# A change to a kernel

A Trainium2 kernel in Tile. Each change is traced through the code before it is run; then its result is given, and at the end why.

## The inputs

From the reference program:

~~~python
D_MODEL = 1024
BATCH = 1
SEQ = 1024
DEPTH = 1
DEC_BATCH = 1
DEC_SEQ = 64
PAST_LEN = 128
CHUNK = 64
HEAD_DIM = 64
H_A = 8
H_B = 8
H_IDX = 8
D_IDX = 64
ROT_DIM = HEAD_DIM // 4
ROPE_THETA = 500000.0
TOPK_MAX = 256
BAND_CHUNKS = 8
BAND_ROWS = BAND_CHUNKS * CHUNK
REL_CLIP = 128
D_FF = 4 * D_MODEL
Q_BLOCK = 128
EPS = 1e-6
ATTN_SCALE = HEAD_DIM ** -0.5
W_A = H_A * HEAD_DIM
W_B = H_B * HEAD_DIM
SPLITS = [W_A, W_A, W_A, H_IDX * D_IDX, D_IDX, H_IDX, W_B, W_B, W_B, D_MODEL, D_MODEL]
SPLIT_POINTS = [sum(SPLITS[:i + 1]) for i in range(len(SPLITS) - 1)]
D_IN = sum(SPLITS)
kernel_name = 'hybrid_streaming_dsa_chunkband_step'
_drawn_inputs = setup_inputs
def setup_inputs(seed: int = 0) -> dict:
    key = jax.random.key(seed)
    ks = jax.random.split(key, 24)
    f32 = jnp.float32
    def nrm(k, shape, scale=1.0):
        return jax.random.normal(k, shape, f32) * scale
    def gain(k, n):
        return 1.0 + 0.01 * jax.random.normal(k, (DEPTH, n), f32)
    rows_b = min(BAND_ROWS, PAST_LEN)
    return {
        'x_prompt': nrm(ks[0], (BATCH, SEQ, D_MODEL)),
        'x_sample': nrm(ks[1], (DEC_BATCH, DEC_SEQ, D_MODEL)),
        'cache_k_a': nrm(ks[2], (DEPTH, DEC_BATCH, PAST_LEN, H_A, HEAD_DIM)),
        'cache_v_a': nrm(ks[3], (DEPTH, DEC_BATCH, PAST_LEN, H_A, HEAD_DIM)),
        'cache_k_idx': nrm(ks[4], (DEPTH, DEC_BATCH, PAST_LEN, D_IDX)),
        'cache_k_b': nrm(ks[5], (DEPTH, DEC_BATCH, rows_b, H_B, HEAD_DIM)),
        'cache_v_b': nrm(ks[6], (DEPTH, DEC_BATCH, rows_b, H_B, HEAD_DIM)),
        'norm_mix': gain(ks[7], D_MODEL),
        'w_in': nrm(ks[8], (DEPTH, D_MODEL, D_IN), D_MODEL ** -0.5),
        'qnorm_a': gain(ks[9], HEAD_DIM),
        'knorm_a': gain(ks[10], HEAD_DIM),
        'knorm_idx': gain(ks[11], D_IDX),
        'qnorm_b': gain(ks[12], HEAD_DIM),
        'knorm_b': gain(ks[13], HEAD_DIM),
        'rel_bias_b': nrm(ks[14], (DEPTH, 2 * REL_CLIP + 1, H_B), 0.5),
        'w_o_a': nrm(ks[15], (DEPTH, W_A, D_MODEL), W_A ** -0.5),
        'w_o_b': nrm(ks[16], (DEPTH, W_B, D_MODEL), W_B ** -0.5),
        'w_out': nrm(ks[17], (DEPTH, D_MODEL, D_MODEL), D_MODEL ** -0.5),
        'norm_ffn': gain(ks[18], D_MODEL),
        'w_up': nrm(ks[19], (DEPTH, D_MODEL, D_FF), D_MODEL ** -0.5),
        'w_down': nrm(ks[20], (DEPTH, D_FF, D_MODEL), D_FF ** -0.5),
    }
def setup_inputs(seed=0):
    import zlib
    import numpy as np
    out = dict(_drawn_inputs(seed))
    spreads = {}
    factors = {'qnorm_a': 8.0,
     'knorm_a': 5.103,
     'knorm_idx': 5.185,
     'qnorm_b': 8.0,
     'knorm_b': 5.616,
     'norm_ffn': 6.464}
    for name, (base, spread) in spreads.items():
        noise = np.random.default_rng([zlib.crc32(name.encode()), seed]).standard_normal(out[name].shape)
        drawn = base * np.exp(spread * noise) if base else spread * noise
        out[name] = __import__('jax').numpy.asarray(drawn.astype(out[name].dtype))
    for name, factor in factors.items():
        out[name] = (out[name] * factor).astype(out[name].dtype)
    return out
~~~

## The kernel

This version passes the check below. Parts that the changes do not touch are left out, as marked.

~~~python
from contextlib import ExitStack
import numpy as np
import concourse.bass as bass
import concourse.tile as tile
from concourse import mybir
from concourse.masks import make_identity
from concourse._compat import with_exitstack
F32 = mybir.dt.float32
F32R = mybir.dt.float32r
BF16 = mybir.dt.bfloat16
I32 = mybir.dt.int32
AF = mybir.ActivationFunctionType
ALU = mybir.AluOpType
AX = mybir.AxisListType
P = 128
D = 1024
KB = D // P
TP = 1024
TS = 64
T = TP + TS
NT = TP // P
H = 8
HD = 64
TOPK_P = 256
TOPK_S = 48
KEYS = TP + P + TS
# ... lines 27 to 33 stand in the diff
TAKEN = -3.0e38
HALF = T // 2
CHUNKS = [(0, 384), (384, 384), (768, 320)]
C_QA, C_KA, C_VA, C_QI, C_QB, C_KB, C_VB, C_G = 0, 512, 1024, 1536, 2120, 2632, 3144, 3656
@with_exitstack
def kernel_body(
    ctx: ExitStack,
    tc: tile.TileContext,
# ... lines 42 to 48 stand in the diff
    x_p, x_s, y_p, y_s = x_p[0], x_s[0], y_p[0], y_s[0]
    flat = lambda a: a[0, 0].rearrange("t h d -> t (h d)")
    cache_ka, cache_va, cache_kb, cache_vb = map(flat, (cache_ka, cache_va, cache_kb, cache_vb))
    o_ka, o_va, o_kb, o_vb, s_ka, s_va, s_kb, s_vb = map(
        flat, (o_ka, o_va, o_kb, o_vb, s_ka, s_va, s_kb, s_vb))
    cache_ki, o_ki, s_ki = cache_ki[0, 0], o_ki[0, 0], s_ki[0, 0]
    w_in, w_o_a, w_o_b, w_out, w_up, w_down = (w[0] for w in (w_in, w_o_a, w_o_b, w_out, w_up, w_down))
    banks = {}
    def psum_part(part, **tags):
        if part in banks:
            banks[part].close()
        banks[part] = ExitStack()
        pool = banks[part].enter_context(
            tc.tile_pool(name="psum" + part, bufs=1, space=bass.MemoryType.PSUM, reuse_waits="tile"))
# ... lines 63 to 69 left out
    def bank(tag, n=512):
        pool, bufs = banks[tag]
        return pool.tile([P, n], F32, tag=tag, name=tag, bufs=bufs)
    dram = ctx.enter_context(tc.tile_pool(name="dram", bufs=1, space=bass.MemoryType.DRAM))
    const = ctx.enter_context(tc.tile_pool(name="const", bufs=1))
# ... lines 75 to 82 left out
    def bcast(ap, n):
        return bass.AP(tensor=ap.tensor, offset=ap.offset, ap=[[0, P], [1, n]])
    def acc():
        return bank("acc")
    def ptile():
        return bank("pt")
    qT_dram = {m: [dram.tile([512, T], F32, name=f"qT_{m}{z}") for z in range(2)] for m in "ab"}
    kT_dram = {m: [dram.tile([512, KEYS], F32, name=f"kT_{m}{z}") for z in range(2)] for m in "ab"}
    v_dram = {m: dram.tile([KEYS, H, 2, HD], F32, name=f"v_{m}") for m in "ab"}
    o_dram = {m: dram.tile([512, T], F32, name=f"o_{m}") for m in "ab"}
    g_dram = dram.tile([2 * D, T], F32, name="g_dram")
    x1_dram = dram.tile([T, D], F32, name="x1_dram")
    xT_dram = [dram.tile([D, HALF], F32, name=f"xT{z}") for z in range(2)]
    h_dram = [dram.tile([8, P, HALF], F32, name=f"h{p}") for p in range(DFF // 256)]
    const.tile([P, 8], F32, name="shift_left")
    ident = const.tile([P, P], F32, name="ident")
    make_identity(nc, ident)
    eps = const.tile([P, 1], F32, name="eps")
    nc.vector.memset(eps, EPS)
# ... lines 102 to 117 stand in the diff
        nc.vector.scalar_tensor_tensor(rs, nt, 1.5, r0, op0=ALU.add, op1=ALU.mult)
        return t["rs"]
    def split(raw, hi, lo, lo_on_vector=False):
        copy(hi, raw)
        if lo_on_vector:
            last["lo"] = nc.vector.tensor_sub(lo, raw, hi)
        else:
            nc.gpsimd.tensor_sub(lo, raw, hi)
    def three(out, pairs, opens=True, closes=True, resumes=False):
        n = len(pairs)
        for i, ((sh, sl), (mh, ml)) in enumerate(pairs):
            nc.tensor.matmul(out, sh, mh, start=(opens and i == 0), stop=False, skip_group_check=resumes)
            nc.tensor.matmul(out, sh, ml, start=False, stop=False, skip_group_check=resumes)
            last = nc.tensor.matmul(out, sl, mh, start=False, stop=(closes and i == n - 1), skip_group_check=resumes)
        return last
    def two(out, triples):
        n = len(triples)
        for i, (s, mh, ml) in enumerate(triples):
            first = nc.tensor.matmul(out, s, mh, start=(i == 0), stop=False)
            nc.tensor.matmul(out, s, ml, start=False, stop=(i == n - 1))
        return first
    def rms_rows(pool, xt, rows, gain):
        xg = pool.tile([P, D], F32, tag="xg", name="xg", bufs=2)
        junk = pool.tile([P, D], mybir.dt.bfloat16, tag="junk", name="junk", bufs=1)
# ... lines 142 to 178 stand in the diff
        z = fw.tile([TS, 512], F32, tag="fold", name="fold", bufs=1)
        copy(hb[:, :n], ps[TS:P, :n])
        nc.vector.tensor_add(z[:, :n], ps[:TS, :n], hb[:, :n])
        return z, TS
    def apply_rope(v, i, rows, heads):
        tab = rope[:rows, i if i < NT else 1]
        a = fw.tile([P, 8, 16], F32, tag="ra", name="ra", bufs=2)
        b = fw.tile([P, 8, 16], F32, tag="rb", name="rb", bufs=2)
        bc = lambda t: t[:, None, :].to_broadcast([rows, heads, t.shape[-1]])
        nc.gpsimd.tensor_mul(a[:rows, :heads], v[:, :, 0:16], bc(tab[:, 0:16]))
        nc.gpsimd.tensor_mul(b[:rows, :heads, 0:8], v[:, :, 8:16], bc(tab[:, 16:24]))
        nc.gpsimd.tensor_mul(b[:rows, :heads, 8:16], v[:, :, 0:8], bc(tab[:, 24:32]))
# ... lines 191 to 197 stand in the diff
        xt = ixw.tile([P, D], F32, tag="xt", name="xt", bufs=3)
        if i < NT:
            last["x"] = nc.sync.dma_start(xt, x_p[i * P:(i + 1) * P])
        else:
            nc.sync.dma_start(xt[:TS], x_s)
        return xt
    def index_keys(kd, rows, c0):
        ps = ptile()
        nc.tensor.transpose(ps[:, :rows], kd[:rows].rearrange("p a d -> p (a d)"), ident[:rows, :rows])
        copy(kih[:, c0:c0 + rows], ps[:, :rows])
        nc.vector.tensor_sub(kil[:, c0:c0 + rows], ps[:, :rows], kih[:, c0:c0 + rows])
# ... lines 209 to 260 stand in the diff
        nc.sync.dma_start(o_ki[i * P:(i + 1) * P] if i < NT else s_ki, kd[:rows, 0, :])
        nc.gpsimd.tensor_copy(kd[:rows, 1, :], kd[:rows, 0, :])
# ... lines 263 to 273 stand in the diff
    def stage_queries(i):
        if i < 2:
            return
# ... lines 277 to 290 stand in the diff
            index_keys(kd, rows, TP + P)
        else:
            index_keys(kd, rows, i * P)
        if i < 2:
            return
        kd, qd, aw, sg = state.pop(i)
        qiT = ix.tile([P, H, P], F32R, tag="qiT", name="qiT", bufs=2)
        for j in range(2):
            ps = ptile()
            for q in range(4):
                nc.tensor.transpose(ps[:, q * rows:(q + 1) * rows],
                                    qd[:rows, 4 * j + q].rearrange("p a d -> p (a d)"), ident[:rows, :rows])
            v = ps[:, :4 * rows].rearrange("p (q r) -> p q r", q=4)
            dst = qiT[:, 4 * j:4 * j + 4, :rows]
            copy(dst, v)
            nc.vector.tensor_sub(dst[HD:P], v[HD:P], dst[HD:P])
        k0, n, wk = (0, P * (i + 1), work[i]) if i < NT else (TP, 192, work_s)
        for h in range(H):
            for c in range(0, n, 512):
                w = min(512, n - c)
                ps = bank("s")
                two(ps[:rows, :w], [(qiT[:, h, :rows], kih[:, k0 + c:k0 + c + w], kil[:, k0 + c:k0 + c + w])])
                r = ps
                nc.scalar.activation(r[:rows, :w], ps[:rows, :w], AF.Relu, scale=aw[:rows, h:h + 1])
                if h == 0:
                    nc.vector.tensor_scalar(wk[:rows, c:c + w], r[:rows, :w], sg[:rows, 0:1], None, op0=ALU.mult)
                else:
                    state["last"] = nc.vector.scalar_tensor_tensor(wk[:rows, c:c + w], r[:rows, :w], sg[:rows, h:h + 1],
                                                                   wk[:rows, c:c + w], op0=ALU.mult, op1=ALU.add)
            if h in between:
# ... lines 321 to 353 stand in the diff
    parted, behind = [], []
    def wide_acc():
        return bank("wide") if next(turn) else acc()
    def rows_to_dram(t, rows, dst, c0, gain=None):
        ps = ptile()
        for j in range(4):
            nc.tensor.transpose(ps[:, j * rows:(j + 1) * rows], t[:rows, j * P:(j + 1) * P], ident[:rows, :rows])
        v = ps[:, :4 * rows].rearrange("p (j r) -> p j r", j=4)
# ... lines 362 to 368 stand in the diff
            parted.append(nc.vector.scalar_tensor_tensor(lo[:, :, :rows], v, gain, hi[:, :, :rows],
                                                         op0=ALU.mult, op1=ALU.subtract).ins)
        for z, part in enumerate((hi, lo)):
            nc.sync.dma_start(dst[z][:, c0:c0 + rows].rearrange("(j p) t -> p j t", p=P), part.bitcast(F32)[:, :, :rows])
    def values_to_dram(t, rows, dst, r0):
        both = pj.tile([P, TP], F32R, tag="pair", name="pair", bufs=3).rearrange("p (h z d) -> p h z d", h=H, z=2)
        split(t[:rows].rearrange("p (h d) -> p h d", d=HD), both[:rows, :, 0], both[:rows, :, 1],
              lo_on_vector=dst is v_dram["a"])
        if dst is v_dram["a"]:
            parted.append(last["lo"].ins)
        nc.sync.dma_start(dst[r0:r0 + rows], both.bitcast(F32)[:rows])
    def keep(nm, t, rows, i):
        if nm[0] == "v":
            values_to_dram(t, rows, v_dram[nm[1]], i * P)
        else:
            rows_to_dram(t, rows, (qT_dram if nm[0] == "q" else kT_dram)[nm[1]], i * P, gain_qb if nm == "qb" else None)
    def project_heads():
        for nm, c0, gn, roped in (("vb", C_VB, None, False), ("kb", C_KB, "kb", False), ("qb", C_QB, "qb", False),
                                  ("ka", C_KA, "ka", True), ("va", C_VA, None, False), ("qa", C_QA, "qa", True)):
            ws = []
            for k in range(KB):
                raw = pj.tile([P, 512], F32, tag="wraw", name="wraw", bufs=2)
                nc.sync.dma_start(raw, w_in[k * P:(k + 1) * P, c0:c0 + 512])
                hi = pj.tile([P, 512], F32R, tag="whi", name="whi", bufs=11)
                lo = pj.tile([P, 512], F32R, tag="wlo", name="wlo", bufs=11)
                split(raw, hi, lo, lo_on_vector=nm in ("va", "qa") and k % 2 == 0)
                ws.append((hi, lo))
            for i in range(NT + 1):
# ... lines 397 to 409 stand in the diff
                    if gn != "qb":
                        nc.gpsimd.tensor_mul(tv, tv, gains[gn][:rows, None, :].to_broadcast([rows, 8, HD]))
                    if roped:
                        apply_rope(tv, i, rows, 8)
                if nm == "qa" and i == NT:
                    behind.append(lambda t=t, rows=rows: keep("qa", t, rows, NT))
# ... lines 416 to 421 left out
                keep(nm, t, rows, i if i < NT else NT + 1)
                if i == NT:
                    nc.sync.dma_start({"ka": s_ka, "va": s_va, "kb": s_kb, "vb": s_vb}[nm], t[:rows])
                elif nm[1] == "a":
                    nc.sync.dma_start((o_ka if nm == "ka" else o_va)[i * P:(i + 1) * P], t)
                elif i >= NT // 2:
                    nc.sync.dma_start((o_kb if nm == "kb" else o_vb)[(i - 4) * P:(i - 3) * P], t)
                yield
            if nm[0] != "q":
                t = pj.tile([P, 512], F32, tag="t", name="t", bufs=3)
# ... lines 432 to 437 stand in the diff
    masks = open_pool("masks")
    mask = {i: masks.tile([P, P * (i + 1)], BF16, name=f"mask{i}") for i in range(2, NT)}
    mask_s = masks.tile([TS, 192], BF16, name="mask_s")
    mask_below = masks.tile([P, 192], BF16, name="mask_below")
    nc.gpsimd.memset(mask_below[:TS], 0.0)
    diag = masks.tile([P, 256], BF16, name="diag")
    nc.gpsimd.memset(diag, 0.0)
    nc.gpsimd.memset(diag[:TS, 192:256], -BIG)
    gs = open_pool("gs")
    kv = open_pool("kv")
    def head_tiles(pool):
        return {nm: pool.tile([P, KEYS if nm[0] == "k" else T], F32R, tag=nm, name=nm, bufs=1)
                for nm in ("kh", "kl", "qT")} | {
            "vhl": pool.tile([P, 10, P], F32R, tag="vhl", name="vhl", bufs=1)}
    turned = {}
    def bias_tile(pool):
        if id(pool) not in turned:
            turned[id(pool)] = pool.tile([P, 640], F32, name="turned")
            nc.gpsimd.memset(turned[id(pool)][:TS, 0:HD], -BIG)
            nc.gpsimd.memset(turned[id(pool)][TS:P, 640 - HD:640], -BIG)
        return turned[id(pool)]
    tk = open_pool("tk", "right")
    psum_part("more", wide=4)
    for _ in heads:
# ... lines 462 to 464 left out
    def choose(vector, scalar):
        blocks = vector + scalar
        nb, nv = len(blocks), len(vector)
        small = lambda nm, dt=F32: tk.tile([P, nb], dt, name=nm)
# ... lines 469 to 471 left out
        def count(j, w, against, op):
            seen = tk.tile([P, TP], BF16, tag="seen", name="seen", bufs=2)
            nc.vector.tensor_scalar(seen[:, :w.shape[1]], w, against, 0.0, op0=op, op1=ALU.add,
                                    accum_out=col(cnt, j))
# ... lines 476 to 478 left out
        ws = [work[i] for i in blocks]
# ... lines 480 to 512 left out
        def mask_out(j):
            i, w = blocks[j], ws[j]
            n = w.shape[1]
            over, same = (tk.tile([P, TP], BF16, tag="seen", name="seen", bufs=2) for _ in range(2))
            nth = tk.tile([P, TP], F32, tag="nth", name="nth", bufs=1)
            nc.vector.tensor_scalar(over[:, :n], w, col(thr, j), 0.0, op0=ALU.is_gt, op1=ALU.add, accum_out=col(cnt, j))
            nc.vector.tensor_scalar(col(need, j), col(cnt, j), -1.0, float(TOPK_P), op0=ALU.mult, op1=ALU.add)
            nc.vector.tensor_scalar(same[:, :n], w, col(thr, j), None, op0=ALU.is_equal)
            nc.vector.tensor_tensor_scan(nth[:, :n], ones.to_broadcast([P, n]), same[:, :n], 0.0,
                                         op0=ALU.mult, op1=ALU.add)
            nc.vector.scalar_tensor_tensor(same[:, :n], nth[:, :n], col(need, j), same[:, :n],
                                           op0=ALU.is_le, op1=ALU.mult)
            nc.vector.tensor_add(over[:, :n], over[:, :n], same[:, :n])
            nc.gpsimd.tensor_scalar(mask[i], over[:, :n], -1.0, BIG, op0=ALU.add, op1=ALU.mult)
        return mask_out
    def gate(m, ws, after=None):
        for c0, n in CHUNKS:
            ps = acc() if after else wide_acc()
            for k in range(KB):
                with tc.issue_after(after()) if after else ExitStack():
# ... lines 533 to 539 stand in the diff
        t = head_tiles(pool)
        kh, kl, qT, vhl = (t[nm].bitcast(F32) for nm in ("kh", "kl", "qT", "vhl"))
        for z in range(2):
            half = slice(z * HD, (z + 1) * HD)
            nc.sync.dma_start(qT[half], qT_dram[mix][z][cols])
            nc.sync.dma_start(kh[half], kT_dram[mix][0][cols])
            nc.sync.dma_start(kl[half], kT_dram[mix][1][cols])
# ... lines 547 to 551 left out
        if mix == "b":
            t["bias"] = bias_tile(pool)
            for r0, c0 in ((0, HD), (TS, 0)):
                nc.sync.dma_start(t["bias"][r0:r0 + TS, c0:c0 + 640 - HD],
                                  bass.AP(tensor=rel_rows.tensor, offset=rel_rows[h:h + 1].offset + r0 + c0,
                                          ap=[[1, TS], [1, 640 - HD]]))
# ... lines 558 to 561 left out
    AHEAD = 2
    marks = []
    with tc.issue_after(state["last"].ins):
        for _ in range(TOPK_S // 8):
            m8 = tk.tile([TS, 8], F32, tag="m8", name="m8", bufs=2)
            nc.vector.max(out=m8, in_=work_s)
            nc.vector.match_replace(out=work_s, in_to_replace=m8, in_values=work_s, imm_value=TAKEN)
        nc.vector.tensor_scalar(mask_s, work_s, 0.5 * (HIDDEN + TAKEN), -BIG, op0=ALU.is_gt, op1=ALU.mult)
        mask_out = choose([2, 3, 4], [5, 6, 7])
# ... lines 571 to 576 stand in the diff
            raw = pj.tile([P, 512], F32, tag="wraw", name="wraw", bufs=2)
            nc.sync.dma_start(raw, w_in[k * P:(k + 1) * P, C_G + g * P:C_G + g * P + 512])
            hi = pj.tile([P, 512], F32R, tag="whi", name="whi", bufs=11)
            lo = pj.tile([P, 512], F32R, tag="wlo", name="wlo", bufs=11)
            split(raw, hi, lo, lo_on_vector=True)
            ws.append((hi, lo))
        lows = last["lo"]
        for q in range(4):
            gate(g + q, [(h[:, q * P:(q + 1) * P], l[:, q * P:(q + 1) * P]) for h, l in ws])
            while behind and q == 2:
# ... lines 587 to 593 stand in the diff
                mask_out(j)
    for nm in ("tk", "pj", "works", "fw"):
        close_pool(nm)
    ring = open_pool("ring", "right")
    def columns_of(w, r0, kb, c0, on_vector=False):
        raw = ring.tile([P, 4, P], F32, tag="raw", name="raw", bufs=3)
        hi = ring.tile([P, 4, P], F32R, tag="hi", name="hi", bufs=RING)
        lo = ring.tile([P, 4, P], F32R, tag="lo", name="lo", bufs=RING)
        src = w[r0 + kb * 4 * P:r0 + (kb + 1) * 4 * P, c0:c0 + P]
        nc.sync.dma_start(raw, src.rearrange("(k p) c -> p k c", p=P))
        split(raw, hi, lo, lo_on_vector=on_vector)
        return [(hi[:, k], lo[:, k]) for k in range(4)]
    at = open_pool("at", "right")
    psum_phase(acc=1, pt=3, s=2, po=2)
    def attention(mix, h, t):
        cols = slice(h * HD, (h + 1) * HD)
        kh, kl, qT, vhl = (t[nm] for nm in ("kh", "kl", "qT", "vhl"))
        bias = t["bias"][:, ::-1] if mix == "b" else None
        scale = -1.0 if mix == "b" else -(HD ** -0.5)
        def probs(rows, q0, k0, n, added):
# ... lines 614 to 620 left out
            for ci, c in enumerate(cs):
# ... lines 622 to 625 left out
                nc.vector.tensor_tensor_reduce(
                    out=m[:rows, c:c + w], in0=ps[:rows, :w], in1=added[:rows, c:c + w], op0=ALU.add, op1=ALU.min,
                    scale=scale, scalar=(3.0e38 if ci == 0 else sm[:rows, ci - 1:ci]), accum_out=sm[:rows, ci:ci + 1])
            last = len(cs) - 1
            nc.scalar.activation(m[:rows, :n], m[:rows, :n], AF.Exp, bias=sm[:rows, last:last + 1], scale=-1.0,
                                 accum_out=sm[:rows, 5:6])
# ... lines 632 to 634 left out
        def weigh(po, units):
            n = len(units)
            done = 0
            while done < n:
                ps = ptile()
                o, batch = 0, []
                while done < n and o + units[done][3] <= 512:
                    srcs, vt, krows, width, qo = units[done]
# ... lines 643 to 657 left out
                for oo, (srcs, vt, krows, width, qo), idx in batch:
                    dst = po[:, qo:qo + width]
# ... lines 660 to 673 left out
        def store(po, n, c0):
            half = at.tile([HD, 256], F32, tag="half", name="half", bufs=2)
# ... lines 676 to 679 left out
        def soften(g):
            if g == 4:
                return [probs(P, TP - TS, TP, 192, bias[:, 448:640] if mix == "b" else mask_below)], None
            ms, first = [], []
# ... lines 684 to 710 left out
    order = (0, 2, 1, 3, 4)
# ... lines 712 to 734 left out
    psum_phase(acc=6, pt=2)
    cp = open_pool("cp", "right")
    oT = {}
    for mix in "ba":
        oT[mix] = cp.tile([P, 4, 2, T], F32R, name=f"oT_{mix}")
        for k in range(4):
            for c0, n in CHUNKS:
                raw = cp.tile([P, 384], F32, tag="oraw", name="oraw", bufs=2)[:, :n]
# ... lines 743 to 746 left out
    turn = iter([0] * 99)
    for m in range(LATE, 2 * D // P):
        gate(m, gate_columns(m))
    for nm in ("gs", "masks", "xn"):
# ... lines 751 to 755 left out
    def load_gates(m, ci):
        c0, n = CHUNKS[ci]
# ... lines 758 to 766 left out
    ahead = [load_gates(*step) for step in steps[:AHEAD]]
    for gts, (m, ci) in zip(ahead, steps):
        open_gates(gts, CHUNKS[ci][1])
    for m in range(KB):
        ws = {mix: columns_of(w, 0, 0, m * P) for mix, w in (("a", w_o_a), ("b", w_o_b))}
        for ci, (c0, n) in enumerate(CHUNKS):
# ... lines 773 to 791 left out
            for z in range(3):
# ... lines 793 to 795 left out
                dst = mT[z][:, m, :, a - 512 * z:b - 512 * z]
# ... lines 797 to 806 left out
    x1 = {i: xp.tile([P, D], F32, name=f"x1_{i}") for i in second_rows + first_rows}
# ... lines 808 to 817 left out
    npool = open_pool("np", "right", reuse_waits="tile")
    g_ffn = npool.tile([P, D], F32, name="g_ffn")
    nc.scalar.dma_start(g_ffn, bcast(norm_ffn, D))
    def ffn_columns(i):
        rows = P if i < NT else TS
        nc.sync.dma_start(x1_dram[i * P:i * P + rows], x1[i][:rows])
        xg = rms_rows(npool, x1[i], rows, g_ffn)
        raw = npool.tile([P, KB, P], F32, tag="turned", name="turned", bufs=2)
        parts = [(i // 4, (i % 4) * P, 0, P)] if i < NT else [(0, 512, 0, 32), (1, 512, 32, 64)]
# ... lines 827 to 839 left out
        for z, c0, r0, r1 in parts:
# ... lines 841 to 845 left out
                raw = ring.tile([P, 2, 256], F32, tag="raw", name="raw", bufs=3)
                hi = ring.tile([P, 2, 256], F32R, tag="hi", name="hi", bufs=RING)
                lo = ring.tile([P, 2, 256], F32R, tag="lo", name="lo", bufs=RING)
# ... lines 849 to 863 left out
    NPAIR = DFF // 256
    NEAR = 8
# ... lines 866 to 884 left out
    for nm in ("np", "xp", "tp"):
        close_pool(nm)
    psum_part("more", pg=1)
    xt = open_pool("xt", reuse_waits="tile")
# ... lines 889 to 902 left out
        for p, nm, t in made:
# ... lines 904 to 909 left out
        ps = begun.pop(p)
# ... lines 911 to 914 left out
        ps, c1 = firsts[p]
# ... lines 916 to 922 left out
        for nm, r, c in (("21", 0, P), ("22", 512, P), ("11", 0, 0), ("12", 512, 0)):
# ... lines 924 to 932 left out
        hi = ring.tile([P, 4, P], F32R, tag="hi", name="hi", bufs=RING)
        lo = ring.tile([P, 4, P], F32R, tag="lo", name="lo", bufs=RING)
        split(src, hi, lo, lo_on_vector=True)
# ... lines 936 to 947 left out
        for nm, z, r in (("11", 0, 0), ("12", 1, 0), ("22", 1, 512), ("21", 0, 512)):
# ... lines 949 to 973 left out
    def first_operands():
        h, w = (xo.tile([P, 4, 2, HALF], F32R, tag=f"x{nm}_of_x", name=f"first_{nm}", bufs=1) for nm in ("B11", "B21"))
        for k in range(4):
            pair = []
            for t, src, on_vector in ((h, h_dram[k][BLOCK["A11"]][:, :512], True),
                                      (w, w_down[k * 256 + P:(k + 1) * 256, :512], True)):
                raw = ring.tile([P, 512], F32, tag="raw", name="raw", bufs=3)
                nc.sync.dma_start(raw, src)
                hi, lo = t[:, k, 0, :512], t[:, k, 1, :512]
# ... lines 983 to 985 left out
    for p in range(NPAIR):
        ahead = p + NEAR < NPAIR
# ... lines 988 to 1029 left out
    for nm in ("up", "hp", "xo", "ring", "xt"):
# ... lines 1031 to 1041 left out
    def down_operands(src, right):
        pool, n = next(slot)
        hi, lo = (pool.tile([P, 2, 512], F32R, tag=z, name=z, bufs=n) for z in ("hi", "lo"))
# ... lines 1045 to 1077 left out
    def few_operands(g):
        few = dp.tile([P, 4, NK, 2, TS], F32R, tag="few", name="few", bufs=1)
        for half in range(0, NK, 4):
            raw = raw_pair().rearrange("p a (k f t) -> p (a k) f t", k=2, f=4)
# ... lines 1082 to 1088 left out
    QUAD = NPAIR // NK
# ... lines 1090 to 1093 left out
    def out_place(of, nm, t):
        r0, c0 = part[nm]
        return of[r0 + t * P:r0 + (t + 1) * P, c0:c0 + 512]
    def add(a, b):
        nc.vector.tensor_add(a, a, b)
    def take(g, nm, t, ps):
# ... lines 1100 to 1103 left out
        last = g == QUAD - 1
# ... lines 1105 to 1129 left out
    for g in range(QUAD):
        few = few_operands(g)
        for nm in ("P1", "P2", "P5", "P6", "P3", "P7", "P4"):
# ... lines 1133 to 1143 left out
            for k in range(NK):
# ... lines 1145 to 1151 left out
                for t in range(4):
                    tok = slice(t * P, (t + 1) * P)
# ... lines 1154 to 1162 left out
            for t in range(4):
# ... lines 1164 to 1166 left out
                tok = slice(t * P, (t + 1) * P)
# ... lines 1168 to 1176 left out
            if nm in ("P2", "P7"):
                dst = y_few[:, :512] if nm == "P2" else y_few[:, 512:]
# ... lines 1179 to 1187 left out
    for nm in ("dc", "fy", "fz", "yp", "fx", "yr", "dp"):
        close_pool(nm)
    banks["main"].close()
_INS = ['x_prompt', 'x_sample', 'cache_k_a', 'cache_v_a', 'cache_k_idx', 'cache_k_b', 'cache_v_b', 'norm_mix', 'w_in',
        'qnorm_a', 'knorm_a', 'knorm_idx', 'qnorm_b', 'knorm_b', 'w_o_a', 'w_o_b', 'w_out', 'norm_ffn', 'w_up', 'w_down']
# ... lines 1193 to 1195 left out
def _rope_table():
    inv = np.power(np.float32(500000.0), -(np.arange(8, dtype=np.float32) / np.float32(8)))
    ang = np.arange(TP, dtype=np.float32)[:, None] * inv[None, :].astype(np.float32)
    c, s = np.cos(ang), np.sin(ang)
    return np.concatenate([c, c, -s, s], axis=1).astype(np.float32)
def kernel(**inputs):
    import concourse.bacc as _bacc
    from concourse.bass_utils import run_bass_kernel_spmd as _run
    nc = _bacc.Bacc("TRN2", target_bir_lowering=False, num_devices=1)
    feed = {n: np.ascontiguousarray(inputs[n]) for n in _INS}
# ... lines 1206 to 1211 stand in the diff
        args.append(nc.dram_tensor(f"in_{n}_dram", a.shape, mybir.dt.from_np(a.dtype), kind="ExternalInput").ap())
    for i, shape in enumerate(_OUTS):
        args.append(nc.dram_tensor(f"out_{i}_dram", shape, F32, kind="ExternalOutput").ap())
    with tile.TileContext(nc, schedule_with_timeline_sim=True) as tc:
        kernel_body(tc, *args)
    r = _run(nc, [arrays], core_ids=[0])
    return tuple(r.results[0][f"out_{i}_dram"] for i in range(len(_OUTS)))
~~~

## The check

Each version is built for the chip and then run in the instruction-level simulator with its race detector on. The run must end, and the outputs must be finite and agree with the reference within bounds. A version can fail by a data race, a semaphore race, a deadlock, NaN or inf, wrong values, a read of memory that it has not written, or a refusal by the build. The simulator fills memory that was never written with NaN and refuses most reads of bytes that still belong to an earlier tile. Tile gives a tile its slot at its first write; tiles of one tag take their slots in the order in which the code first writes them, while other ready work may be reordered; a deadlock over slots is found when the kernel is built.

## Change 1, to the kernel above

~~~diff
--- before.py
+++ after.py
@@ -27,7 +27,7 @@
 DFF = 4096
 EPS = 1e-6
 RING = 5
-FIRST = 5
+FIRST = 8
 WARM = 18
 BIG = 1e30
 HIDDEN = -2.0e38
@@ -42,7 +42,7 @@
     x_p, x_s, cache_ka, cache_va, cache_ki, cache_kb, cache_vb,
     norm_mix, w_in, qnorm_a, knorm_a, knorm_idx, qnorm_b, knorm_b,
     w_o_a, w_o_b, w_out, norm_ffn, w_up, w_down,
-    rope_tab, rel_rows,
+    rope_tab, rel_rows, x_turned, norm_turned,
     y_p, y_s, o_ka, o_va, o_ki, o_kb, o_vb, s_ka, s_va, s_ki, s_kb, s_vb,
 ):
     nc = tc.nc
@@ -102,16 +102,17 @@
     def copy(out, in_):
         return nc.scalar.activation(out, in_, AF.Copy)
     last = {}
-    def rstd(pool, ss, n, rows, width):
+    def rstd(pool, ss, n, rows, width, small=None):
         t = {k: pool.tile([P, 8], F32, tag=k, name=k, bufs=3) for k in ("ms", "sd", "r0", "nt", "rs")}
         ms, sd, r0, nt, rs = (t[k][:rows, :width] for k in ("ms", "sd", "r0", "nt", "rs"))
-        nc.vector.tensor_scalar(ms, ss[:rows, :width], 1.0 / n, EPS, op0=ALU.mult, op1=ALU.add)
-        last["root"] = nc.scalar.activation(sd, ss[:rows, :width], AF.Sqrt, bias=eps[:rows], scale=1.0 / n)
+        nc.vector.tensor_scalar(ms, ss[:rows, :width], 1.0 / n, EPS if small is None else small, op0=ALU.mult, op1=ALU.add)
+        nc.scalar.activation(sd, ss[:rows, :width], AF.Sqrt, bias=eps[:rows] if small is None else small, scale=1.0 / n)
         nc.vector.reciprocal(r0, sd)
         if width == 1:
             nc.vector.scalar_tensor_tensor(nt, r0, r0, ms, op0=ALU.mult, op1=ALU.mult)
             nc.vector.tensor_scalar(nt, nt, -0.5, 1.5, op0=ALU.mult, op1=ALU.add)
             nc.vector.tensor_mul(rs, nt, r0)
+            last["ms"] = ms
             return t["rs"]
         nc.vector.scalar_tensor_tensor(nt, r0, -0.5, r0, op0=ALU.mult, op1=ALU.mult)
         nc.vector.tensor_mul(nt, nt, ms)
@@ -142,37 +143,26 @@
         ss = pool.tile([P, 8], F32, tag="ss", name="ss", bufs=3)
         nc.scalar.activation(junk[:rows], xt[:rows], AF.Square, accum_out=ss[:rows, 0:1])
         rs = rstd(pool, ss, D, rows, 1)
-        last["scaled"] = nc.vector.scalar_tensor_tensor(xg[:rows], xt[:rows], rs[:rows, 0:1], gain[:rows],
-                                                        op0=ALU.mult, op1=ALU.mult)
+        nc.vector.scalar_tensor_tensor(xg[:rows], xt[:rows], rs[:rows, 0:1], gain[:rows], op0=ALU.mult, op1=ALU.mult)
         return xg
-    def to_columns(xg, rows, dst, c0):
-        for j in range(2):
-            ps = ptile()
-            for q in range(4):
-                k = 4 * j + q
-                nc.tensor.transpose(ps[:, q * rows:(q + 1) * rows], xg[:rows, k * P:(k + 1) * P],
-                                    ident[:rows, :rows])
-            v = ps[:, :4 * rows].rearrange("p (q r) -> p q r", q=4)
-            hi = dst[:, 4 * j:4 * j + 4, 0, c0:c0 + rows]
-            last["turned"] = copy(hi, v)
-            nc.vector.tensor_sub(dst[:, 4 * j:4 * j + 4, 1, c0:c0 + rows], v, hi)
     warm = const.tile([P, 1], F32, name="warm")
     nc.scalar.activation(warm, eps, AF.Sqrt)
     xn_pool = open_pool("xn")
     xnT = xn_pool.tile([P, KB, 2, T], F32R, name="xnT")
+    xsT = xn_pool.tile([P, T], F32R, tag="by_token", name="xsT", bufs=1)[:, :D].rearrange("p (k t) -> p k t", k=KB)
     fw = open_pool("fw", "right")
     works = open_pool("works", "right")
-    works.tile([P, 40], F32, name="shift_right")
+    by_row = works.tile([P, 40], F32, name="by_row")
+    row_scale, row_eps = by_row[:, :NT + 1], by_row[:, 16:NT + 17]
     work = {i: works.tile([P, P * (i + 1)], F32, name=f"work{i}") for i in range(2, NT)}
     work_s = works.tile([TS, 192], F32, name="work_s")
-    xsT = fw.tile([P, KB, P], F32R, name="xsT")
     rope = fw.tile([P, NT, 32], F32, name="rope")
     gains = {nm: fw.tile([P, HD], F32, name=f"g_{nm}") for nm in ("qa", "ka", "ki", "kb")}
     gain_qb = fw.tile([P, 1], F32, name="gain_qb")
     def project(i, ps, w, n):
         if i < NT:
             tok = slice(i * P, (i + 1) * P)
-            three(ps[:, :n], [((xnT[:, k, 0, tok], xnT[:, k, 1, tok]), w[k]) for k in range(KB)])
+            last["projected"] = three(ps[:, :n], [((xnT[:, k, 0, tok], xnT[:, k, 1, tok]), w[k]) for k in range(KB)])
             return ps, P
         two(ps[:, :n], [(xsT[:, k, :], *w[k]) for k in range(KB)])
         hb = fw.tile([TS, 512], F32, tag="foldb", name="foldb", bufs=1)
@@ -191,7 +181,7 @@
         nc.gpsimd.tensor_add(v[:, :, 0:16], a[:rows, :heads], b[:rows, :heads])
     ix = open_pool("ix")
     ixw = open_pool("ixw", "right")
-    g_mix = ixw.tile([P, D], F32, name="g_mix")
+    g_mix = ixw.tile([P, KB], F32, name="g_mix")
     kih = ix.tile([P, KEYS], F32R, name="kih")
     kil = ix.tile([P, KEYS], F32R, name="kil")
     def load_x(i):
@@ -209,52 +199,63 @@
     psum_phase(acc=2, pt=2)
     psum_part("more", s=4)
     SPLIT = 320
+    def index_weights(n, name):
+        return [(ixw.tile([P, 2 * SPLIT], F32, tag="wraw", name="wraw", bufs=4)[:, :2 * n].rearrange("p (k c) -> p k c", k=2),
+                 *(ixw.tile([P, 2, n], F32R, name=f"{name}{z}{j}") for z in "hl")) for j in range(KB // 2)]
+    def load_weights(ws, j, c0, n):
+        nc.sync.dma_start(ws[j][0], w_in[2 * j * P:(2 * j + 2) * P, c0:c0 + n].rearrange("(k p) c -> p k c", p=P))
+    PIECES = tuple((c0, min(2 * P, T - c0)) for c0 in range(0, T, 2 * P))
+    def piece(i):
+        n = PIECES[i][1]
+        return [ixw.tile([P, 8 * P], F32, tag="xc", name="xc", bufs=3)[:, :4 * n].rearrange("p (k t) -> p k t", k=4)
+                for _ in range(2)]
+    def load_piece(i, raws, k0, k1):
+        c0, n = PIECES[i]
+        k = k0 % 4
+        nc.sync.dma_start(raws[k0 // 4][:, k:k + k1 - k0],
+                          x_turned[:, KB * c0 + k0 * n:KB * c0 + k1 * n].rearrange("p (k t) -> p k t", t=n))
+    def split_piece(i, raws, k):
+        c0, n = PIECES[i]
+        hi, lo, raw = xnT[:, k, 0, c0:c0 + n], xnT[:, k, 1, c0:c0 + n], raws[k // 4][:, k % 4]
+        last["piece"] = nc.scalar.activation(hi, raw, AF.Copy, scale=g_mix[:, k:k + 1])
+        nc.vector.scalar_tensor_tensor(lo, raw, g_mix[:, k:k + 1], hi, op0=ALU.mult, op1=ALU.subtract)
+    def split_weights(ws, j, on_pool):
+        raw, hi, lo = ws[j]
+        last["piece"] = copy(hi, raw)
+        (nc.gpsimd if on_pool else nc.vector).tensor_sub(lo, raw, hi)
+        return [(hi[:, q], lo[:, q]) for q in range(2)]
+    def row_stats(i):
+        rows = P if i < NT else TS
+        xt = xts.pop(i)
+        ss = ixw.tile([P, 8], F32, tag="ss", name="ss", bufs=3)
+        with tc.issue_after(last["piece"].ins):
+            nc.scalar.activation(xt[:rows], xt[:rows], AF.Square, accum_out=ss[:rows, 0:1])
+        rs = rstd(ixw, ss, D, rows, 1)
+        nc.vector.tensor_scalar(row_eps[:rows, i:i + 1], last["ms"], EPS, None, op0=ALU.mult)
+        nc.vector.tensor_copy(row_scale[:rows, i:i + 1], rs[:rows, 0:1])
+    nc.sync.dma_start(g_mix, norm_turned)
+    w_keys, x0 = index_weights(584 - SPLIT, "wk"), piece(0)
+    for j in range(KB // 2):
+        load_weights(w_keys, j, C_QI + SPLIT, 584 - SPLIT)
+        load_piece(0, x0, 2 * j, 2 * j + 2)
+    x1 = piece(1)
+    for k in (0, 4):
+        load_piece(1, x1, k, k + 4)
     xts = {0: load_x(0)}
-    nc.sync.dma_start(g_mix, bcast(norm_mix, D))
-    def index_weights(c0, n, name):
-        ws = []
-        for j in range(0, KB, 2):
-            raw = ixw.tile([P, 2 * SPLIT], F32, tag="wraw", name="wraw", bufs=4)[:, :2 * n].rearrange("p (k c) -> p k c", k=2)
-            last["w"] = nc.sync.dma_start(raw, w_in[j * P:(j + 2) * P, c0:c0 + n].rearrange("(k p) c -> p k c", p=P))
-            ws.append((raw, *(ixw.tile([P, 2, n], F32R, name=f"{name}{z}{j}") for z in "hl")))
-        return ws
-    xts[1] = load_x(1)
-    w_keys = index_weights(C_QI + SPLIT, 584 - SPLIT, "wk")
-    nc.sync.dma_start(gains["ki"], bcast(knorm_idx, HD))
-    nc.sync.dma_start(rope, rope_tab.rearrange("(t p) c -> p t c", p=P))
-    xts[2] = load_x(2)
-    zeros = ixw.tile([P, 512], BF16, name="zeros")
+    zeros = ixw.tile([P, 256], BF16, name="zeros")
     nc.vector.memset(zeros, 0.0)
     idle = bank("s")
     for _ in range(WARM):
-        nc.tensor.matmul(idle, zeros[:, :P], zeros, start=True, stop=True)
-    def two_parts(ws, turn, behind):
-        for j, (raw, hi, lo) in enumerate(ws):
-            with tc.issue_after(behind[j].ins):
-                copy(hi, raw)
-            with tc.issue_after(last["scaled"].ins):
-                (nc.gpsimd if j % 2 == turn else nc.vector).tensor_sub(lo, raw, hi)
-        return [(hi[:, q], lo[:, q]) for _, hi, lo in ws for q in range(2)]
+        nc.tensor.matmul(idle, zeros[:, :P], zeros[:, None, :].to_broadcast([P, 2, 256]), start=True, stop=True)
     state = {}
-    def stage_columns(i):
-        rows = P if i < NT else TS
-        with ExitStack() as order:
-            for name in () if i == 0 else ("root", "scaled") if i == 1 else ("turned",):
-                order.enter_context(tc.issue_after(last[name].ins))
-            xg = rms_rows(ixw, xts.pop(i), rows, g_mix)
-        if i + 3 <= NT and i != 1:
-            xts[i + 3] = load_x(i + 3)
-        to_columns(xg, rows, xnT, i * P)
-        if i == NT:
-            nc.vector.tensor_copy(xsT.rearrange("p k (a r) -> p k a r", a=2), xnT[:, :, :, TP:T])
     def stage_keys(i):
         rows = P if i < NT else TS
-        z1, _ = project(i, acc(), parts["keys"], 584 - SPLIT)
-        kd = ix.tile([P, 2, HD], F32, tag="kd", name="kd", bufs=3)
+        z1 = state.pop(i, None) or project(i, acc(), parts["keys"], 584 - SPLIT)[0]
+        kd = ix.tile([P, 2, HD], F32, tag="kd", name="kd", bufs=6)
         ss = ix.tile([P, 8], F32, tag="ss", name="ss", bufs=3)
         jk = ix.tile([P, HD], F32, tag="jk", name="jk", bufs=1)
         nc.scalar.activation(jk[:rows], z1[:rows, 192:256], AF.Square, accum_out=ss[:rows, 0:1])
-        rs = rstd(ix, ss, HD, rows, 1)
+        rs = rstd(ix, ss, HD, rows, 1, row_eps[:rows, i:i + 1])
         nc.vector.scalar_tensor_tensor(kd[:rows, 0, :], z1[:rows, 192:256], rs[:rows, 0:1],
                                        gains["ki"][:rows], op0=ALU.mult, op1=ALU.mult)
         apply_rope(kd[:rows, 0:1, :], i, rows, 1)
@@ -263,11 +264,12 @@
         state[i] = (kd,)
         if i < 2:
             return
-        qd = ix.tile([P, H, 2, HD], F32, tag="qd", name="qd", bufs=2)
-        copy(qd[:rows, 5:8, 0, :], z1[:rows, :192].rearrange("p (h d) -> p h d", d=HD))
-        aw = ix.tile([P, H], F32, tag="aw", name="aw", bufs=3)
-        sg = ix.tile([P, H], F32, tag="sg", name="sg", bufs=3)
-        nc.scalar.activation(aw[:rows], z1[:rows, 256:264], AF.Abs)
+        qd = ix.tile([P, H, 2, HD], F32, tag="qd", name="qd", bufs=4)
+        scale = row_scale[:rows, i:i + 1]
+        nc.scalar.activation(qd[:rows, 5:8, 0, :], z1[:rows, :192].rearrange("p (h d) -> p h d", d=HD), AF.Copy, scale=scale)
+        aw = ix.tile([P, H], F32, tag="aw", name="aw", bufs=6)
+        sg = ix.tile([P, H], F32, tag="sg", name="sg", bufs=6)
+        nc.scalar.activation(aw[:rows], z1[:rows, 256:264], AF.Abs, scale=scale)
         nc.vector.tensor_scalar(sg[:rows], z1[:rows, 256:264], 0.0, 2.0, op0=ALU.is_ge, op1=ALU.mult)
         nc.gpsimd.tensor_scalar(sg[:rows], sg[:rows], -1.0, 1.0, op0=ALU.add, op1=ALU.mult)
         state[i] = (kd, qd, aw, sg)
@@ -277,14 +279,15 @@
         rows = P if i < NT else TS
         kd, qd, aw, sg = state[i]
         z0, _ = project(i, acc(), parts["queries"], SPLIT)
-        copy(qd[:rows, 0:5, 0, :], z0[:rows, :320].rearrange("p (h d) -> p h d", d=HD))
+        nc.scalar.activation(qd[:rows, 0:5, 0, :], z0[:rows, :320].rearrange("p (h d) -> p h d", d=HD), AF.Copy,
+                             scale=row_scale[:rows, i:i + 1])
         apply_rope(qd[:rows, :, 0, :], i, rows, H)
-        copy(qd[:rows, :, 1, :], qd[:rows, :, 0, :])
+        nc.gpsimd.tensor_copy(qd[:rows, :, 1, :], qd[:rows, :, 0, :])
     def stage_scores(i, between={}):
         rows = P if i < NT else TS
         kd = state[i][0]
         if i == NT:
-            cd = ix.tile([P, 2, HD], F32, tag="kd", name="cd", bufs=3)
+            cd = ix.tile([P, 2, HD], F32, tag="kd", name="cd", bufs=6)
             for a in range(2):
                 nc.sync.dma_start(cd[:, a, :], cache_ki)
             index_keys(cd, P, TP)
@@ -321,33 +324,76 @@
                 next(between[h])
         if i < NT:
             nc.gpsimd.memset(wk[:TS, n - HD:n], HIDDEN)
-    stage_columns(0)
-    turned_first, load_third = last["turned"], last["x"]
-    stage_columns(1)
-    parts = {"keys": two_parts(w_keys, 2, (last["root"], turned_first, last["turned"], last["turned"]))}
-    with tc.issue_after(load_third.ins):
-        w_queries = index_weights(C_QI, SPLIT, "wq")
-    with tc.issue_after(last["w"].ins):
-        for nm, g in (("qa", qnorm_a), ("ka", knorm_a), ("kb", knorm_b)):
-            nc.sync.dma_start(gains[nm], bcast(g, HD))
-        for half in (slice(0, HD), slice(HD, P)):
-            nc.sync.dma_start(gain_qb[half], bass.AP(tensor=qnorm_b.tensor, offset=qnorm_b.offset, ap=[[1, HD], [1, 1]]))
-        xts[4] = load_x(4)
+    parts = {"keys": [], "queries": []}
+    both = [bank("s") for _ in range(2)]
+    for j in range(KB // 2):
+        parts["keys"] += split_weights(w_keys, j, j % 2 == 1)
+        for k in (2 * j, 2 * j + 1):
+            split_piece(0, x0, k)
+            for i, ps in enumerate(both):
+                tok = slice(i * P, (i + 1) * P)
+                three(ps[:, :584 - SPLIT], [((xnT[:, k, 0, tok], xnT[:, k, 1, tok]), parts["keys"][k])], k == 0, k == KB - 1)
+    state.update(enumerate(both))
+    w_queries = index_weights(SPLIT, "wq")
+    for j in range(KB // 2):
+        load_weights(w_queries, j, C_QI, SPLIT)
+    nc.sync.dma_start(gains["ki"], bcast(knorm_idx, HD))
+    nc.sync.dma_start(rope, rope_tab.rearrange("(t p) c -> p t c", p=P))
+    xts[1] = load_x(1)
+    xts[2] = load_x(2)
+    x2 = piece(2)
+    for k in (0, 4):
+        load_piece(2, x2, k, k + 4)
+    def next_piece(i, raws):
+        for k in range(KB):
+            split_piece(i, raws, k)
+    next_piece(1, x1)
+    for i in (2, 3):
+        state[i] = project(i, bank("s"), parts["keys"], 584 - SPLIT)[0]
+    for j in range(KB // 2):
+        parts["queries"] += split_weights(w_queries, j, j % 2 == 1)
+    row_stats(0)
+    stage_keys(0)
+    xts[3] = load_x(3)
+    x3 = piece(3)
+    for k in (0, 4):
+        load_piece(3, x3, k, k + 4)
+    for nm, g in (("qa", qnorm_a), ("ka", knorm_a), ("kb", knorm_b)):
+        nc.sync.dma_start(gains[nm], bcast(g, HD))
+    for half in (slice(0, HD), slice(HD, P)):
+        nc.sync.dma_start(gain_qb[half], bass.AP(tensor=qnorm_b.tensor, offset=qnorm_b.offset, ap=[[1, HD], [1, 1]]))
     nc.gpsimd.tensor_scalar(gain_qb, gain_qb, HD ** -0.5, 1.0, op0=ALU.mult, op1=ALU.mult)
-    for i in range(1, NT + 2):
-        if 2 <= i <= NT:
-            stage_columns(i)
-        if i == 3:
-            parts["queries"] = two_parts(w_queries, 1, [last["turned"]] * 4)
-        stage_keys(i - 1)
-        if i == 4:
-            stage_queries(2)
-            for j in range(3):
-                stage_scores(j)
-        if i != 3:
-            stage_queries(i - 1)
-        if 5 <= i <= NT:
-            stage_scores(i - 2)
+    def with_rows(i, ahead):
+        row_stats(i)
+        if ahead <= NT:
+            xts[ahead] = load_x(ahead)
+        stage_keys(i)
+    with_rows(1, 4)
+    with_rows(2, 5)
+    stage_queries(2)
+    x4 = piece(4)
+    for k in (0, 4):
+        load_piece(4, x4, k, k + 4)
+    next_piece(2, x2)
+    with_rows(3, 6)
+    stage_queries(3)
+    with tc.issue_after(last["projected"].ins):
+        for i in range(3):
+            stage_scores(i)
+    with_rows(4, 7)
+    stage_queries(4)
+    with tc.issue_after(last["projected"].ins):
+        stage_scores(3)
+    with_rows(5, 8)
+    stage_queries(5)
+    next_piece(3, x3)
+    with tc.issue_after(last["projected"].ins):
+        stage_scores(4)
+    next_piece(4, x4)
+    nc.vector.tensor_copy(xsT.rearrange("p k (a r) -> p k a r", a=2), xnT[:, :, :, TP:T])
+    for i in range(6, NT + 1):
+        with_rows(i, 9)
+        stage_queries(i)
     close_pool("ixw")
     pj = open_pool("pj", "right")
     turn = iter([0] * FIRST + [0, 1, 1] * 200)
@@ -362,7 +408,7 @@
         both = pj.tile([P, TP], F32R, tag="pair", name="pair", bufs=3).rearrange("p (z j t) -> p z j t", z=2, j=4)
         hi, lo = both[:, 0], both[:, 1]
         if gain is None:
-            copy(hi[:, :, :rows], v)
+            last["turned"] = copy(hi[:, :, :rows], v)
             parted.append(nc.vector.tensor_sub(lo[:, :, :rows], v, hi[:, :, :rows]).ins)
         else:
             nc.scalar.activation(hi[:, :, :rows], v, AF.Copy, scale=gain)
@@ -397,13 +443,13 @@
                 z, rows = project(i, wide_acc(), ws, 512)
                 t = pj.tile([P, 512], F32, tag="t", name="t", bufs=3)
                 if gn is None:
-                    copy(t[:rows], z[:rows, :512])
+                    nc.scalar.activation(t[:rows], z[:rows, :512], AF.Copy, scale=row_scale[:rows, i:i + 1])
                 else:
                     ss = pj.tile([P, 8], F32, tag="ss", name="ss", bufs=3)
                     nc.scalar.activation(t[:rows], z[:rows, :512], AF.Square)
                     nc.vector.tensor_reduce(out=ss[:rows], in_=t[:rows].rearrange("p (h d) -> p h d", d=HD),
                                             axis=AX.X, op=ALU.add)
-                    rs = rstd(pj, ss, HD, rows, 8)
+                    rs = rstd(pj, ss, HD, rows, 8, row_eps[:rows, i:i + 1])
                     tv = t[:rows].rearrange("p (h d) -> p h d", d=HD)
                     nc.vector.tensor_mul(tv, z[:rows, :512].rearrange("p (h d) -> p h d", d=HD),
                                          rs[:rows, :, None].to_broadcast([rows, 8, HD]))
@@ -432,6 +478,8 @@
                 nc.sync.dma_start(t, {"ka": cache_ka, "va": cache_va, "kb": cache_kb, "vb": cache_vb}[nm])
                 keep(nm, t, P, NT)
     heads = project_heads()
+    stage_scores(NT - 3, {7: heads})
+    stage_scores(NT - 2, {3: heads, 7: heads})
     stage_scores(NT - 1, {3: heads, 7: heads})
     stage_scores(NT, {3: heads, 7: heads})
     close_pool("ix")
@@ -533,7 +581,7 @@
                     last["gated"] = three(ps[:, :n], [(ws[k], (xnT[:, k, 0, c0:c0 + n], xnT[:, k, 1, c0:c0 + n]))],
                                           k == 0, k == KB - 1)
             s = gs.tile([P, 384], F32, tag="gate", name="gate", bufs=2)
-            last["gate"] = copy(s[:, :n], ps[:, :n])
+            nc.vector.tensor_mul(s[:, :n], ps[:, :n], spread[:, c0:c0 + n])
             nc.sync.dma_start(g_dram[m * P:(m + 1) * P, c0:c0 + n], s[:, :n])
     def load_head(mix, h, pool):
         cols = slice(h * HD, (h + 1) * HD)
@@ -571,6 +619,14 @@
     nc.sync.dma_start(mask_below[TS:], mask_s)
     todo = [(mix, h) for mix in "ba" for h in range(H)]
     first_head = load_head(*todo[0], kv)
+    spread = xn_pool.tile([P, T], F32, tag="by_token", name="spread", bufs=1)
+    for j in range(0, NT + 1, 4):
+        ps, c0 = ptile(), 0
+        for i in range(j, min(j + 4, NT + 1)):
+            rows = P if i < NT else TS
+            nc.tensor.transpose(ps[:, c0:c0 + rows], row_scale[:rows, i:i + 1].to_broadcast([rows, P]), ident[:rows, :rows])
+            c0 += rows
+        copy(spread[:, j * P:j * P + c0], ps[:, :c0])
     for g in range(0, EARLY, 4):
         ws = []
         for k in range(KB):
@@ -587,7 +643,7 @@
                 with tc.issue_after(last["gated"].ins):
                     behind.pop()()
             if g + q == EARLY - 2:
-                with tc.issue_after(last["gate"].ins):
+                with tc.issue_after(last["turned"].ins):
                     nc.scalar.activation(warm, eps, AF.Exp)
         with tc.issue_after(lows.ins):
             for j in range(6):
@@ -1206,6 +1262,11 @@
     feed["rope_tab"] = _rope_table()
     rows = np.minimum(1 + np.arange(768), 256)
     feed["rel_rows"] = np.ascontiguousarray(np.asarray(inputs["rel_bias_b"])[0].T[:, rows])
+    x = np.concatenate([np.asarray(inputs["x_prompt"])[0], np.asarray(inputs["x_sample"])[0]]).T.reshape(KB, P, T)
+    cuts = (*range(0, T, 2 * P), T)
+    feed["x_turned"] = np.ascontiguousarray(
+        np.concatenate([x[:, :, a:b].transpose(1, 0, 2).reshape(P, -1) for a, b in zip(cuts, cuts[1:])], axis=1))
+    feed["norm_turned"] = np.ascontiguousarray(np.asarray(inputs["norm_mix"])[0].reshape(KB, P).T)
     arrays, args = {}, []
     for n, a in feed.items():
         arrays[f"in_{n}_dram"] = a
~~~

### Trace

1. The hunks in order.
- FIRST goes from 5 to 8. Two DRAM arguments are added, `x_turned` and `norm_turned`.
- `rstd` gains `small` and records `last["ms"]`. `to_columns` goes.
- `xsT` moves to xn_pool tag `by_token`; `by_row` gives `row_scale` and `row_eps`.
- `g_mix` is [P,8]. xnT is filled in five pieces through tag `xc` (bufs 3).
- kd has 6 slots, aw/sg 6, qd 4. Four `s` banks hold early key projections.
- Head copies take `row_scale` or `row_eps`. Three more head steps run between scores.
- `gate` multiplies by `spread`. The host builds two arrays.

2. Algebra. xnT now holds x·g without the row factor r. For a normed head, r·z/sqrt(mean(r²z²)+EPS) equals z/sqrt(mean(z²)+EPS/r²), and 1/r² is `ms`. `row_eps = ms*EPS` gives that. Both uses in `rstd` take it: `ms` through the second scalar of `tensor_scalar`, `sd` through the bias. Values use `AF.Copy, scale=row_scale`. Indexer weights use Abs with a positive scale, and the sign is unaffected. Indexer queries are scaled in both parts, 5:8 and 0:5. Gates are scaled per token. No consumer of a projection is left unscaled in the printed lines.

3. Host layout. x is [1088,1024].T reshaped (8,128,1088). Piece (a,b) becomes [128, 8·n] at column 8·a. `load_piece` reads `KB*c0 + k0*n`: for piece 1, k0=4, that is 2048+1024, which is block k=4. Last piece: c0=1024, n=64, columns 8192 to 8704 = 8·1088. `norm_turned[p,k]` is norm[k·128+p], matching `g_mix[:, k:k+1]`. Feed order ends rope_tab, rel_rows, x_turned, norm_turned, as in the signature.

4. Is xnT written before each projection? Rows 0,1 follow split_piece(0); 2,3 follow next_piece(1); 4,5 follow next_piece(2); 6,7 follow next_piece(3). For row 8, xsT is copied from xnT[..., 1024:1088] after next_piece(4). Each is closed by program order plus dependency tracking.

5. Can tag `xc` with 3 slots deadlock? First writes run x0a, x0b, x1a, x1b, x2a, and so on. x1b needs x0a released, yet its load stands before `split_piece(0, ...)`. The splits of x0a need only g_mix, x0 loads and w_keys, none of which needs x1b. x2b waits for x1a (next_piece(1)), x3b for x2a (next_piece(2)), x4b for x3a (next_piece(3)). Each of those readers depends only on its own loads, and every `issue_after` edge points to an earlier instruction. Other ready work may pass the blocked load. There is no cycle.

6. Tags xt and wraw. xts 0, 1, 2 fill three slots; xts[3] follows row_stats(0), and 4 to 8 follow row_stats(1) to row_stats(5). The four wq raws follow the four key splits.

7. Slots in ix. qd tiles are 2..8 by row. qd6, qd7, qd8 need qd2, qd3, qd4, whose scores stand before the loop. qd5..qd8 stay live: exactly 4. kd6, kd7, kd8 take kd0..kd2; `cd` takes kd3, already scored. aw8 and sg8 take row 2's. All close.

8. PSUM. `s` has 4 banks: idle, two in `both`, then rows 2 and 3. The fifth request waits for idle, released after the warm matmuls. The next `s` use is stage_scores(2), after stage_keys(3) has read the four. acc 2 + pt 2 + s 4 = 8 banks. The two interleaved groups in `both` lie in different banks, so each `start` clears only its own bits; the Trainium skill's PSUM page makes the clear per bank and quadrant.

9. Is `wide` asked for before it exists? next(heads) calls before `psum_part("more", wide=4)`: 1+2+2+2=7. `turn` starts with 8 zeros and another 0. All seven use acc.

10. Space in the index phase, bytes. xn: 69632+4352=73984. ix: 9728 (kih, kil) +3072+96+256+480+16384+384+8192=38592. fw: 1024+1024+32+4096+2048=8224. works: 160+16896+768=17824. ixw: 32+12288+10240+12288+16896+20480+512+96+480=73312. Visible const about 640. The sum is 212576 against about 208 KiB, about 250 to spare. Lines 75 to 82 are left out, so the margin is not exact. With `pj` and ix together: 640+73984+38592+8224+17824+68160=207424.

11. Space with tk open: 640+73984+9728 (masks)+3072 (gs)+21760 (kv)+8224+17824+68160+about 8500 = about 211900. This fits by roughly 1 KB; the growth here is only 256 (4352 in, 4096 out). In the attention phase xn is 4352 larger, and the `at` tiles are partly left out, so no total can be formed.

12. `spread` shares the `by_token` slot with xsT. Its first write waits for xsT's release. The last xsT readers are the qa projection at i=8, already run through `for _ in heads`. The `behind` lambda only stores t. Three loops: j=0 fills 512 columns, j=4 fills 512, j=8 fills 64 into `spread[:, 1024:1088]`, all 1088. The transpose input [rows,128] with step 0 gives [128,rows], with each column r of its token. by_row rows 64 and up of column 8 are never written, and never read, because `rows` is 64.

13. Operands of the new operations. `gate`: one PSUM and one SBUF input on VectorE, output SBUF: legal. GpSimd's new copy `qd[..., 1, :]` and weight subtractions touch SBUF only. The warm matmul gives `zeros` as [P,2,256] against a [P,512] output: 512 elements each and one bank. Whether the builder compares ranks is not printed; the counts agree.

14. Names. `last["turned"]` is set by the ka and qa paths before the Exp preload reads it. `last["piece"]` is an ACT instruction before each row_stats. `last["projected"]` is set for rows below 8 and read only after such rows. `last["root"]`, `"scaled"`, `"gate"` and `"w"` have no remaining printed reader. The orderings removed with them were issue-order hints, not data waits; data order is derived from accesses.

15. `state.pop(i, None) or project(...)`: rows 0 to 3 return the stored bank, and row 4 onward projects. The tuple stored afterwards replaces the bank under the same key.

16. Weighing. Nothing printed leads to a failure. The riskiest new access is the early fill of `xc`, closed by the independent readers of step 5. Next come the `by_token` reuse, closed by `for _ in heads`, and the index-phase margin of about 250 bytes with its unseen lines. A build refusal over space is the main remaining risk. The forecast is a pass.

Verdict before the run: it passes the check (chance of passing: 80 in 100).

### Result

The version passed the check.

## Why change 1 passed

A near version was refused by the build:

~~~text
ValueError: Not enough space for pool "tk" with 8.375 kb per partition, max_allocated=0 in MemoryType.SB. There was 5.25 kb per partition left
  Pool allocated at kernel.py:78
  line 1275, in kernel: kernel_body(tc, *args)
~~~

From that version to this one:

~~~diff
--- before.py
+++ after.py
@@ -150,4 +150,5 @@
     xn_pool = open_pool("xn")
     xnT = xn_pool.tile([P, KB, 2, T], F32R, name="xnT")
+    xsT = xn_pool.tile([P, T], F32R, tag="by_token", name="xsT", bufs=1)[:, :D].rearrange("p (k t) -> p k t", k=KB)
     fw = open_pool("fw", "right")
     works = open_pool("works", "right")
@@ -156,5 +157,4 @@
     work = {i: works.tile([P, P * (i + 1)], F32, name=f"work{i}") for i in range(2, NT)}
     work_s = works.tile([TS, 192], F32, name="work_s")
-    xsT = fw.tile([P, KB, P], F32R, name="xsT")
     rope = fw.tile([P, NT, 32], F32, name="rope")
     gains = {nm: fw.tile([P, HD], F32, name=f"g_{nm}") for nm in ("qa", "ka", "ki", "kb")}
@@ -243,9 +243,9 @@
         load_piece(1, x1, k, k + 4)
     xts = {0: load_x(0)}
-    zeros = ixw.tile([P, 512], BF16, name="zeros")
+    zeros = ixw.tile([P, 256], BF16, name="zeros")
     nc.vector.memset(zeros, 0.0)
     idle = bank("s")
     for _ in range(WARM):
-        nc.tensor.matmul(idle, zeros[:, :P], zeros, start=True, stop=True)
+        nc.tensor.matmul(idle, zeros[:, :P], zeros[:, None, :].to_broadcast([P, 2, 256]), start=True, stop=True)
     state = {}
     def stage_keys(i):
@@ -485,10 +485,4 @@
     close_pool("ix")
     masks = open_pool("masks")
-    spread = masks.tile([P, T], F32, name="spread")
-    for i in range(NT + 1):
-        rows = P if i < NT else TS
-        ps = ptile()
-        nc.tensor.transpose(ps[:, :rows], row_scale[:rows, i:i + 1].to_broadcast([rows, P]), ident[:rows, :rows])
-        copy(spread[:, i * P:i * P + rows], ps[:, :rows])
     mask = {i: masks.tile([P, P * (i + 1)], BF16, name=f"mask{i}") for i in range(2, NT)}
     mask_s = masks.tile([TS, 192], BF16, name="mask_s")
@@ -626,4 +620,12 @@
     todo = [(mix, h) for mix in "ba" for h in range(H)]
     first_head = load_head(*todo[0], kv)
+    spread = xn_pool.tile([P, T], F32, tag="by_token", name="spread", bufs=1)
+    for j in range(0, NT + 1, 4):
+        ps, c0 = ptile(), 0
+        for i in range(j, min(j + 4, NT + 1)):
+            rows = P if i < NT else TS
+            nc.tensor.transpose(ps[:, c0:c0 + rows], row_scale[:rows, i:i + 1].to_broadcast([rows, P]), ident[:rows, :rows])
+            c0 += rows
+        copy(spread[:, j * P:j * P + c0], ps[:, :c0])
     for g in range(0, EARLY, 4):
         ws = []
~~~

SBUF space is the tightest point. The near version was refused at `tk`: the message gives 8.375 KB asked (8576 bytes) and 5.25 KB left (5376), 3200 short. There `spread` was a separate 4352-byte tile in `masks`, and `xsT` a separate 4096-byte tile in `fw`, both held while `tk` opens.

Here both use one 4352-byte slot in `xn_pool` under `tag="by_token"`, `bufs=1`. At `tk` the change is +4352 - 4096 - 4352 = -4096, so 9472 bytes are free for 8576, leaving 896.

Sharing is sound because `spread` is first written after the head loop has run every `project` that reads `xsT`. Tile tracks the release, and the grouped transposes fill 512 + 512 + 64 = 1088 columns before `gate` reads them.

Moving `xsT` costs 256 bytes in the earlier index phase. Halving `zeros` from 1024 to 512 bytes pays for that. The printed tiles there sum to about 212576 of about 208 KiB. By the room the message gives, likely 288 are left. The full-size `zeros` would then not fit (not run).

The rule, from the code and the message: every pool open at once must fit one partition's space.

On a chip. No chip run of this version is shown, and a pass in the simulator leaves that open.

The trace in hindsight. The forecast was right. Step 11 decided it: its items sum to 211968 with `tk` at 8576, so its "roughly 1 KB" stands beside the 896 bytes the message implies. Step 10's 212576 recounts, with its constants taken as about 640. Step 12 closes the `by_token` reuse by the finished head loop. Steps 5 to 8 recount: three `xc` slots, four `qd`, and the fifth `s` request waiting for `idle`. The pass settles the open doubts: the inexact totals in steps 10 and 11, the attention-phase total that could not be formed, and the builder's acceptance of the `[P, 2, 256]` operand in step 13.

To carry over. When a change adds a long-lived tile to a nearly full SBUF, sum every pool open at each later pool opening in bytes. When it shares a slot with an older tile, check that the older tile's last reader stands before the new first write.
